# A change to a kernel

A Trainium2 kernel in raw Bass for eight cores. Each change is traced through the code before it is run; then its result is given, and at the end why.

## The inputs

From the reference program:

~~~python
D_MODEL = 1024
BATCH = 32
SEQ = 256
DEPTH = 4
DEC_BATCH = 4
DEC_SEQ = 2048
PAST_LEN = 256
GRID_W = 64
N_MIXERS = 3
D_FF = 4 * D_MODEL
D_RNN = D_MODEL
LRU_BLOCK = 256
N_LRU_BLOCKS = D_RNN // LRU_BLOCK
LRU_CONV_W = 4
LRU_C = 8.0
CONF_CONV_W = 31
NA_HEAD_DIM = 64
NA_HEADS = D_MODEL // NA_HEAD_DIM
NA_WIN_ROWS = 8
NA_WIN_COLS = 16
Q_BLOCK = 128
ATT_SCALE = NA_HEAD_DIM ** -0.5
EPS = 1e-6
N_LRU_LAYERS = (DEPTH + 2) // 3
N_CONV_LAYERS = (DEPTH + 1) // 3
N_NA_LAYERS = DEPTH // 3
F32 = jnp.float32
def setup_inputs(seed: int = 0) -> dict:
    key = jax.random.key(seed)
    ks = iter(jax.random.split(key, 48))
    def nrm(shape, s):
        return jax.random.normal(next(ks), shape, F32) * s
    d = D_MODEL
    u = jax.random.uniform(next(ks), (N_LRU_LAYERS, 2, D_RNN), F32, 0.9, 0.999)
    a_base = u ** (1.0 / LRU_C)
    lru_lambda = jnp.log(a_base) - jnp.log1p(-a_base)
    return {
        'x_prompt': nrm((BATCH, SEQ, d), 1.0),
        'x_sample': nrm((DEC_BATCH, DEC_SEQ, d), 1.0),
        'state_lru': nrm((DEC_BATCH, N_LRU_LAYERS, 2, D_RNN), 0.5),
        'cache_k': nrm((DEC_BATCH, N_NA_LAYERS, PAST_LEN, NA_HEADS, NA_HEAD_DIM), 1.0),
        'cache_v': nrm((DEC_BATCH, N_NA_LAYERS, PAST_LEN, NA_HEADS, NA_HEAD_DIM), 1.0),
        'c': nrm((DEC_BATCH, d), 1.0),
        'c_ctx': nrm((d,), 1.0),
        'w_mod': nrm((DEPTH, d, 6 * d), 0.5 * d ** -0.5),
        'b_mod': nrm((DEPTH, 6 * d), 0.02),
        'w_ff1': nrm((DEPTH, d, D_FF), d ** -0.5),
        'w_ff2': nrm((DEPTH, D_FF, d), D_FF ** -0.5),
        'lru_w_in': nrm((N_LRU_LAYERS, d, 2 * D_RNN), d ** -0.5),
        'lru_conv_w': nrm((N_LRU_LAYERS, LRU_CONV_W, D_RNN), LRU_CONV_W ** -0.5),
        'lru_conv_b': nrm((N_LRU_LAYERS, D_RNN), 0.02),
        'lru_w_a': nrm((N_LRU_LAYERS, 2, N_LRU_BLOCKS, LRU_BLOCK, LRU_BLOCK), LRU_BLOCK ** -0.5),
        'lru_b_a': nrm((N_LRU_LAYERS, 2, D_RNN), 0.02),
        'lru_w_x': nrm((N_LRU_LAYERS, 2, N_LRU_BLOCKS, LRU_BLOCK, LRU_BLOCK), LRU_BLOCK ** -0.5),
        'lru_b_x': nrm((N_LRU_LAYERS, 2, D_RNN), 0.02),
        'lru_lambda': lru_lambda,
        'lru_w_out': nrm((N_LRU_LAYERS, D_RNN, d), D_RNN ** -0.5),
        'conf_w_pw1': nrm((N_CONV_LAYERS, d, 2 * d), d ** -0.5),
        'conf_b_pw1': nrm((N_CONV_LAYERS, 2 * d), 0.02),
        'conf_dw_w': nrm((N_CONV_LAYERS, CONF_CONV_W, d), CONF_CONV_W ** -0.5),
        'conf_dw_b': nrm((N_CONV_LAYERS, d), 0.02),
        'conf_ln_g': 1.0 + nrm((N_CONV_LAYERS, d), 0.02),
        'conf_ln_b': nrm((N_CONV_LAYERS, d), 0.02),
        'conf_w_pw2': nrm((N_CONV_LAYERS, d, d), d ** -0.5),
        'conf_b_pw2': nrm((N_CONV_LAYERS, d), 0.02),
        'na_w_qkv': nrm((N_NA_LAYERS, d, 3 * d), d ** -0.5),
        'na_w_o': nrm((N_NA_LAYERS, d, d), d ** -0.5),
        'na_rpb': nrm((N_NA_LAYERS, NA_HEADS, 2 * NA_WIN_ROWS - 1, 2 * NA_WIN_COLS - 1), 0.1),
        'final_g': 1.0 + nrm((d,), 0.02),
    }
~~~

## The kernel

This version passes the check below. Parts that the changes do not touch are left out, as marked.

~~~python
import numpy as np
from contextlib import ExitStack
import concourse.bass as bass
import concourse.mybir as mybir
from concourse.bass_utils import run_bass_kernel_spmd
F32 = mybir.dt.float32
BF16 = mybir.dt.bfloat16
ALU = mybir.AluOpType
AF = mybir.ActivationFunctionType
T = 2048
D = 1024
NCH = 8
TB = 512
NTB = 4
# ... lines 15 to 19 left out
def _smalls_layout():
    off = {}
    cur = 0
    def add(name, n):
        nonlocal cur
        off[name] = (cur, n)
# ... lines 26 to 57 left out
class Waits:
# ... lines 59 to 61 left out
    def wait_ge(self, sem, value):
        if value > self.held.get(sem.name, 0):
            self.engine.wait_ge(sem, value)
            self.held[sem.name] = value
# ... lines 66 to 70 left out
def att_banks():
    groups = []
    for g in range(4):
# ... lines 74 to 81 left out
        for js in local:
            bank, off = [], 0
            for j in js:
                qs = []
                for i in range(4 * g, 4 * g + 4):
                    lo, hi = max(0, i - 2), min(15, i + 2)
                    if i < 2:
                        lo, hi = 0, 3
                    elif i > 13:
                        lo, hi = 12, 15
# ... lines 92 to 120 left out
    return ADDS[s + 1]
def weight_tiles():
    tiles = []
    for l in range(LAYERS):
# ... lines 125 to 131 stand in the diff
        else:
            tiles += [('qkv', 0, c) for c in range(NCH)]
            tiles += [('wo', 0, hf) for hf in range(2)]
        for g in range(NG):
            tiles += [('ff1', l, 2 * g), ('ff1', l, 2 * g + 1), ('ff2', l, 2 * g), ('ff2', l, 2 * g + 1)]
    return tiles
TILES = weight_tiles()
TILE_AT = {t: n for n, t in enumerate(TILES)}
# ... lines 140 to 145 left out
def build_program():
# ... lines 147 to 153 left out
    w_mod = din('w_mod', [4, D, 6 * D])
# ... lines 155 to 175 left out
    with es:
# ... lines 177 to 186 left out
        cch = sb('cch', [128, 2, 32], F32)
        gb2 = sb('gb2', [128, 8], F32)
        hbias = sb('hbias', [128, 64], F32)
        wm3 = sb('wm3', [128, 64], F32)
        quart = sb('quart', [128, 1], F32)
        scr = sb('scr', [128, 18496], F32)
        ps = es.enter_context(nc.psum_tensor('ps', [128, 8, 512], F32))
        def sem(name):
            return es.enter_context(nc.semaphore(name))
# ... lines 196 to 202 stand in the diff
        s_ldo = sem('ld_o')
        s_sty = [sem('st_y%d' % i) for i in range(4)]
        s_ones, s_scb, s_cexp, s_cch = sem('ones'), sem('scb'), sem('cexp'), sem('cch')
        s_modmm, s_mod = sem('modmm'), sem('mod')
        s_sq, s_stat, s_ln, s_rstd = sem('sq'), sem('stat'), sem('ln'), sem('rstd')
        s_tmp, s_ha, s_hv = sem('tmp'), sem('h_act'), sem('h_dve')
        s_f1, s_relu, s_hid, s_f2, s_fres = sem('f1'), sem('relu'), sem('hid'), sem('f2'), sem('fres')
        s_lrec, s_ltap, s_lcv, s_lg, s_lt = sem('lrec'), sem('ltap'), sem('lcv'), sem('lg'), sem('lt')
        s_lx, s_lb, s_lsc, s_lgm, s_lge = sem('lx'), sem('lb'), sem('lsc'), sem('lgm'), sem('lge')
        s_ly, s_lst, s_lo, s_lres = sem('ly'), sem('lst'), sem('lo'), sem('lres')
        s_stx, s_rla = sem('st_x'), sem('reload_a')
        s_rl = [sem('reload%d' % i) for i in range(4)]
        s_pw1, s_sg, s_zp, s_tw, s_dw, s_yev = sem('pw1'), sem('sg'), sem('zp'), sem('tw'), sem('dw'), sem('yev')
        s_ysq, s_ybf, s_cst, s_cln, s_csq = sem('ysq'), sem('ybf'), sem('cst'), sem('cln'), sem('csq')
        s_cini, s_gb2, s_xb2, s_t1, s_zs = sem('cini'), sem('gb2'), sem('xb2'), sem('t1'), sem('zs')
        s_pw2, s_cres, s_ldt = sem('pw2'), sem('cres'), sem('ld_dwt')
        s_zf = [sem('z_phase%d' % i) for i in range(2)]
        s_zb = [sem('z_back%d' % i) for i in range(4)]
        s_ninit, s_qkv, s_qev, s_kvf, s_kvb = sem('ninit'), sem('qkv'), sem('qev'), sem('kvf'), sem('kvb')
        s_S, s_add, s_exp, s_pv = sem('S'), sem('add'), sem('exp'), sem('pv')
        s_den, s_R, s_on, s_no, s_nres = sem('den'), sem('R'), sem('on'), sem('no'), sem('nres')
        s_out = sem('out')
        def S(name, idx=None):
# ... lines 226 to 231 left out
        def scr_bf16(off, n):
            return scr[:, off:off + n // 2].bitcast(BF16)
# ... lines 234 to 236 left out
        eps_ap = S('eps', 0)
        one_ap = S('one', 0)
        def n_f1(l, g, tb, c):
            return ((l * NG + g) * NTB + tb) * G + c + 1
# ... lines 241 to 247 stand in the diff
                return s_f1, n_f1(l, k // 2, NTB - 1, G - 1)
            if kind == 'ff2':
                return s_f2, n_f2(l, k // 2, NTB - 1, NCH - 1)
            if kind == 'lin':
                return s_lgm, l * 8 + 2 * k + 2
            if kind == 'lax':
                return s_lg, (l * 8 + 4 * k + 4) * 8
            if kind == 'lout':
# ... lines 256 to 265 left out
        def wtile(t):
            return wr[TILE_AT[t] % 4]
        hid = scr_bf16(0, G * T).rearrange("p (c n) -> p c n", c=G)
        rl = [scr_f32(8192 + 512 * i, 512) for i in range(3)]
# ... lines 270 to 276 stand in the diff
        lset = [[xflat[:, 6144 * u + 2048 * i:6144 * u + 2048 * i + 2048] for i in range(3)] for u in range(2)]
        lH = xflat[:, 12288:14336]
# ... lines 279 to 285 stand in the diff
            return u if d == 0 else 1 - u
        def n_unit(j, c, u):
            return (j * 8 + c) * 2 + u
        tw = [scr[:, 576 * i:576 * i + 576].bitcast(BF16)[:, 0:1152].rearrange("p (s n) -> p s n", s=9) for i in range(4)]
        dwtab = scr[:, 2304:3456].rearrange("p (g n) -> p g n", g=32)
        ybf = [scr[:, 3488 + 256 * i:3744 + 256 * i].bitcast(BF16) for i in range(2)]
        ysq = [scr[:, 4000 + 256 * i:4256 + 256 * i].bitcast(BF16) for i in range(2)]
# ... lines 293 to 318 left out
        def h_out(r, tb, c):
            dst = h[:, c, tb * TB:(tb + 1) * TB]
# ... lines 321 to 324 left out
            if r == 5:
                return sqs[tb % 2][:, c, :]
            return h[:, c, tb * TB:(tb + 1) * TB]
        def tensor_program(pe):
# ... lines 329 to 337 stand in the diff
                        mm = pe.matmul(ps[:, bank, col:col + 1], wt[:, k, j * 128:(j + 1) * 128], scb[:, k:k + 1],
                                       start=(k == 0), stop=(k == 7))
                mm.then_inc(s_modmm, 1)
            def h_ready(r, tb):
# ... lines 342 to 351 left out
            def lru(l, j):
                r1, r, base = 2 * l, 2 * l + 1, j * 8
                def win(c):
                    w.wait_ge(*tile_ready(TILE_AT['lin', j, c // 2]))
                    return wtile(('lin', j, c // 2))[:, 0:4096].rearrange("p (k n) -> p k n", k=8)
                def rec(c, off, tb):
                    wt, col = win(c), 256 + c % 2 * 128
                    for k in range(NCH):
                        mm = pe.matmul(psf[:, off + tb * TB:off + (tb + 1) * TB], wt[:, k, col:col + 128],
# ... lines 361 to 373 stand in the diff
                        for t2 in range(2):
                            tb = 2 * lru_half(d, u) + t2
                            for k in range(2):
                                mm = pe.matmul(ps[:, 4 + 2 * (q % 2) + t2, :],
# ... lines 378 to 387 stand in the diff
                        for k in range(NCH):
                            mm = pe.matmul(ps[:, tb, :], wt[:, k, col:col + 128], h[:, k, tb * TB:(tb + 1) * TB],
                                           start=(k == 0), stop=(k == NCH - 1))
                    mm.then_inc(s_lgm, 1)
                for tb in range(3):
                    h_ready(r1, tb)
                    rec(0, 0, tb)
                for tb in range(2):
                    rec(1, 2048, tb)
                h_ready(r1, 3)
                rec(0, 0, 3)
                w.wait_ge(s_ln, r1 * NTB + 4)
# ... lines 400 to 424 stand in the diff
                        v = tb * NCH + oc
                        w.wait_ge(*tile_ready(TILE_AT['lout', j, oc // 4]))
                        if v >= 4:
                            w.wait_ge(s_lres, j * 32 + v - 3)
                        else:
                            w.wait_ge(s_lge, base + 8)
                        for k in range(NCH):
                            w.wait_ge(s_ly, (base + k) * 2 + 2)
# ... lines 433 to 438 left out
            def conf(l):
                r1, r = 2 * l, 2 * l + 1
                for c in range(NCH):
# ... lines 442 to 444 left out
                    for tb in range(NTB):
# ... lines 446 to 450 left out
                        elif i == 3:
                            w.wait_ge(s_ln, r1 * NTB + 4)
                            w.wait_ge(s_mod, mod_base(l) + 4)
# ... lines 454 to 494 left out
            def qkv_out(x):
                c, p = x // 12, x % 12
                wt = wtile(('qkv', 0, c))[:, 0:3072].rearrange("p (k n) -> p k n", k=8)
# ... lines 498 to 506 left out
                else:
                    w.wait_ge(s_mod, mod_base(2) + 4)
# ... lines 509 to 641 left out
        def scalar_program(act):
# ... lines 643 to 662 left out
            def root(r, tb):
# ... lines 664 to 670 left out
                act.activation(out=rstd[tb % 2], in_=ps[:, 6, :], func=AF.Ln, bias=eps_ap,
                               scale=1.0 / D).then_inc(s_ln, 1)
                w.wait_ge(s_ln, i + 1)
                act.activation(out=rstd[tb % 2], in_=rstd[tb % 2], func=AF.Exp, scale=-0.5).then_inc(s_rstd, 1)
# ... lines 675 to 681 stand in the diff
                               scale=mod[:, l, a + 8 + c:a + 9 + c]).then_inc(s_ha, 1)
            def lru(l, j):
                base = j * 8
                ocw, ocb = SM_OFF['lru_cw'][0], SM_OFF['lru_cb'][0]
# ... lines 686 to 718 stand in the diff
                w.wait_ge(s_tmp, (2 * l * NTB + 4) * NCH)
                if j:
# ... lines 721 to 731 stand in the diff
                    if c:
                        w.wait_ge(s_ly, (base + c) * 2)
                    table('gelu_apprx_tanh_and_others')
                    act.activation(out=lG, in_=psf[:, 0:2048], func=AF.Gelu_apprx_tanh).then_inc(s_lge, 1)
                tail(2 * l + 1, True)
            def conf(l):
# ... lines 738 to 740 left out
                for c in range(NCH):
                    for tb in range(NTB):
# ... lines 743 to 746 left out
                        act.activation(out=sg[i % 2], in_=ps[:, (2 * i + 1) % 8, :], func=AF.Sigmoid,
                                       bias=sm[:, ob1 + 8 + c:ob1 + 9 + c]).then_inc(s_sg, 1)
                for g in range(32):
# ... lines 750 to 753 left out
                    act.activation(out=yf(g), in_=ps[:, g % 4, :], func=AF.Identity, bias=db).then_inc(s_yev, 1)
                    if g >= 2:
                        w.wait_ge(s_cst, g - 1)
                    act.activation(out=ysq[g % 2], in_=ps[:, g % 4, :], func=AF.Square, bias=db).then_inc(s_ysq, 1)
                table('natural_log_exp_and_others')
                w.wait_ge(s_cln, 3)
                act.activation(out=crstd, in_=crstd, func=AF.Ln, bias=eps_ap).then_inc(s_csq, 1)
                w.wait_ge(s_csq, 1)
                act.activation(out=crstd, in_=crstd, func=AF.Exp, scale=-0.5).then_inc(s_csq, 1)
                table('silu_and_others')
                for g in range(32):
# ... lines 765 to 767 left out
                    act.activation(out=zst[g % 4], in_=yf(g), func=AF.Silu, bias=sm[:, olb + g:olb + g + 1],
                                   scale=sm[:, olg + g:olg + g + 1]).then_inc(s_zs, 1)
# ... lines 770 to 778 left out
            def denominators(u):
# ... lines 780 to 785 left out
                act.activation(out=R, in_=R, func=AF.Exp, scale=-1.0).then_inc(s_R, 1)
            def attention(l):
# ... lines 788 to 791 left out
                for s in range(NSTEP):
# ... lines 793 to 796 left out
                    if b < 2:
                        w.wait_ge(s_S, s + 1)
                        act.activation(out=PT[s % 3], in_=ps[:, 2 * (s % 2):2 * (s % 2) + 2, :], func=AF.Exp,
                                       bias=sm[:, ocb + 7:ocb + 8]).then_inc(s_exp, 1)
                    else:
# ... lines 802 to 805 left out
                        act.activation(out=PT[s % 3][:, :, 0:n], in_=ps[:, 2 * (s % 2):2 * (s % 2) + 2, 0:n],
                                       func=AF.Exp).then_inc(s_exp, 1)
# ... lines 808 to 848 left out
            act.activation(out=cch[:, 0, :], in_=sm[:, o:o + n], func=AF.Exp, scale=-1.0).then_inc(s_cexp, 1)
            w.wait_ge(s_cexp, 1)
            act.activation(out=cch[:, 0, :], in_=cch[:, 0, :], func=AF.Ln, bias=one_ap).then_inc(s_cexp, 1)
# ... lines 852 to 866 left out
        def vector_program(dve):
            w = Waits(dve)
            def mod_add(l, lo, hi, bank):
                o = SM_OFF['bmod'][0] + l * 48
                dve.tensor_tensor(out=mod[:, l, lo:hi], in0=ps[:, bank, lo:hi], in1=sm[:, o + lo:o + hi],
                                  op=ALU.add).then_inc(s_mod, 1)
            def mod_one(l, a, done):
                w.wait_ge(s_mod, mod_base(l) + done)
                dve.tensor_scalar(out=mod[:, l, a:a + 8], in0=mod[:, l, a:a + 8], scalar1=1.0, scalar2=None,
                                  op0=ALU.add).then_inc(s_mod, 1)
            def times_root(r, tb, c):
# ... lines 878 to 881 left out
                    if n % 2 == 0:
                        w.wait_ge(s_ha, n // 2 + 1)
                    else:
                        w.wait_ge(s_hv, n // 2 + 1)
# ... lines 886 to 892 stand in the diff
                                      op0=ALU.mult, op1=ALU.add).then_inc(s_hv, 1)
            def final(tb, c):
                n = tb * NCH + c
# ... lines 896 to 899 left out
                dve.scalar_tensor_tensor(out=stg[n % 4], in0=xs(c, tb), scalar=sm[:, o + c:o + c + 1],
                                         in1=rstd[tb % 2], op0=ALU.mult, op1=ALU.mult).then_inc(s_out, 1)
            def lru(l, j):
                base, r = j * 8, 2 * l + 1
                ocw, oh0 = SM_OFF['lru_cw'][0], SM_OFF['h0'][0]
# ... lines 905 to 911 stand in the diff
                            (dst[:, :, 0:255], src[:, :, 1:256], sm[:, k0 + 2:k0 + 3]),
                            (dst[:, :, 0:254], src[:, :, 2:256], sm[:, k0 + 3:k0 + 4]),
                            (dst[:, 1:8, 0:1], src[:, 0:7, 255:256], wm3[:, v * 4:v * 4 + 1]),
                            (dst[:, 0:7, 255:256], src[:, 1:8, 0:1], wm3[:, v * 4 + 2:v * 4 + 3]),
                            (dst[:, 0:7, 254:256], src[:, 1:8, 0:2], wm3[:, v * 4 + 3:v * 4 + 4])]
                    for i, (o, x, wt) in enumerate(taps):
                        if i:
                            w.wait_ge(s_lcv, v * 7 + i)
                        dve.scalar_tensor_tensor(out=o, in0=x, scalar=wt, in1=o, op0=ALU.mult, op1=ALU.add).then_inc(s_lcv, 1)
                    w.wait_ge(s_lcv, v * 7 + 6)
                    if c >= 4:
# ... lines 923 to 935 stand in the diff
                        st = A[:, lo + (SEG - 1 if d else 0):lo + HT:SEG]
# ... lines 937 to 942 stand in the diff
                        idx = (j * 2 + d) * 8 + c
                        lo = lru_half(d, u) * HT
                        if u == 0:
                            init = sm[:, oh0 + idx:oh0 + idx + 1]
                        else:
                            w.wait_ge(s_lsc, n * 2)
                            init = lH[:, HT:HT + 1] if d else lH[:, HT - 1:HT]
                        if d == 0:
                            part = slice(lo, lo + HT)
                        else:
# ... lines 953 to 959 stand in the diff
                    for o, x in ((o0, lH[:, SEG - 1:HT:SEG]), (o0 + 4, C[:, HT + SEG - 1:T:SEG]),
                                 (o1, C[:, 0:HT:SEG]), (o1 + 4, lH[:, HT:T:SEG])):
# ... lines 962 to 983 stand in the diff
                        w.wait_ge(s_lo, j * 32 + v + 1)
                        if oc < 3:
                            w.wait_ge(s_rla, 16 * (j + 1))
                        else:
                            w.wait_ge(s_rl[tb], 16 * (j + 1))
                        dve.scalar_tensor_tensor(out=xs(oc, tb), in0=ps[:, v % 4, :], scalar=mod[:, l, 16 + oc:17 + oc],
                                                 in1=xs(oc, tb), op0=ALU.mult, op1=ALU.add).then_inc(s_lres, 1)
                        tail_products(r, tb, oc)
                tail_end(r)
            def conf(l):
                r = 2 * l + 1
                ob1, ob2, omk = SM_OFF['cf_b1'][0], SM_OFF['cf_b2'][0], SM_OFF['mask32'][0]
                def taps(g):
# ... lines 997 to 999 left out
                    dve.tensor_tensor(out=tw[g % 4].rearrange("p s (q c) -> p (s q) c", q=4),
                                      in0=dwtab[:, g, :].unsqueeze(2).to_broadcast([128, 36, 32]),
                                      in1=sm[:, omk:omk + 32].unsqueeze(1).to_broadcast([128, 36, 32]),
                                      op=ALU.mult).then_inc(s_tw, 1)
# ... lines 1004 to 1009 left out
                dve.tensor_tensor(out=gb2[:], in0=mod[:, l, 16:24], in1=sm[:, ob2:ob2 + 8], op=ALU.mult).then_inc(s_gb2, 1)
                for c in range(NCH):
# ... lines 1012 to 1015 left out
                    for tb in range(NTB):
                        i = c * 4 + tb
                        w.wait_ge(s_sg, i + 1)
                        for s2 in range(2):
                            dve.scalar_tensor_tensor(
# ... lines 1021 to 1024 left out
                                op1=ALU.mult).then_inc(s_zp, 1)
                    w.wait_ge(s_zp, c * 12 + 8)
                    dve.tensor_scalar(out=zr[:, 1:32, 0:4], in0=zr[:, 0:31, 64:68], scalar1=m_ap, scalar2=None,
                                      op0=ALU.mult).then_inc(s_zp, 1)
                    dve.tensor_scalar(out=zr[:, 0:31, 68:72], in0=zr[:, 1:32, 4:8], scalar1=m_ap, scalar2=None,
                                      op0=ALU.mult).then_inc(s_zp, 1)
# ... lines 1031 to 1036 left out
                for g in range(32):
# ... lines 1038 to 1043 left out
                    if g % 4 == 0:
                        c = g // 4
                        dve.tensor_scalar(out=xT[:, c, :], in0=xT[:, c, :], scalar1=gb2[:, c:c + 1], scalar2=None,
                                          op0=ALU.add).then_inc(s_xb2, 1)
                w.wait_ge(s_cst, 32)
                dve.tensor_scalar(out=cmean, in0=ps[:, 4, :], scalar1=1.0 / D, scalar2=None, op0=ALU.mult).then_inc(s_cln, 1)
                w.wait_ge(s_cln, 1)
                dve.tensor_tensor(out=crstd, in0=cmean, in1=cmean, op=ALU.mult).then_inc(s_cln, 1)
# ... lines 1052 to 1054 left out
                for g in range(32):
# ... lines 1056 to 1058 left out
                    dve.tensor_tensor(out=yf(g), in0=yf(g), in1=crstd, op=ALU.mult).then_inc(s_t1, 1)
                w.wait_ge(s_xb2, 8)
                for tb in range(NTB):
                    for oc in range(NCH):
                        v = tb * NCH + oc
                        w.wait_ge(s_pw2, v + 1)
                        for s2 in range(2):
                            x = xs(oc, tb)[:, 256 * s2:256 * s2 + 256].rearrange("p (u q) -> p q u", q=4)
                            y = ps[:, v % 4, :].rearrange("p (q s u) -> p s q u", q=4, s=2)[:, s2]
                            dve.scalar_tensor_tensor(out=x, in0=y, scalar=mod[:, l, 16 + oc:17 + oc], in1=x, op0=ALU.mult,
                                                     op1=ALU.add).then_inc(s_cres, 1)
                        tail_products(r, tb, oc)
                tail_end(r)
            def kv_bf16(x):
# ... lines 1073 to 1080 left out
                else:
                    if c >= 2:
                        w.wait_ge(s_pv, (c - 1) * 4 * NB)
                    dst = Va[c % 2][:, 4 * tb:4 * tb + 4, :].rearrange("p t (a f) -> p t a f", a=3)[:, :, 0:3:2, :]
# ... lines 1085 to 1095 left out
            def add_bias(s):
# ... lines 1097 to 1099 left out
                for (j, i0, n, off, pieces) in BANKS[g][b]:
                    for (sl, m, o) in pieces:
                        dst = ps[:, 2 * (s % 2):2 * (s % 2) + 2, o * 128:(o + m) * 128]
                        tt = dve.tensor_tensor(out=dst, in0=dst, in1=Fb[c % 2][:, :, sl * 128:(sl + m) * 128], op=ALU.add)
                tt.then_inc(s_add, 1)
            def normalise(u):
                c, g = u // 4, u % 4
                w.wait_ge(s_R, u + 1)
                if c < NCH - 1:
                    if u >= 4:
                        w.wait_ge(s_sto[g], 16 * c)
                    dst = ost[g]
                else:
                    w.wait_ge(s_qkv, 12 * NCH)
                    dst = h[:, c, g * TB:(g + 1) * TB]
# ... lines 1115 to 1169 left out
            def mlp(l):
                r = 2 * l + 1
                for g in range(NG):
# ... lines 1173 to 1178 left out
                    for tb in range(NTB):
                        for c in range(G):
# ... lines 1181 to 1183 left out
                            dve.tensor_tensor(out=hid[:, c, tb * TB:(tb + 1) * TB], in0=q, in1=q,
                                              op=ALU.mult).then_inc(s_hid, 1)
                    for tb in range(NTB):
                        for oc in range(NCH):
# ... lines 1188 to 1191 left out
                            dve.scalar_tensor_tensor(out=xs(oc, tb), in0=ps[:, 3 + (v - 1) % 3, :],
                                                     scalar=mod[:, l, 40 + oc:41 + oc], in1=xs(oc, tb), op0=ALU.mult,
                                                     op1=ALU.add).then_inc(s_fres, 1)
# ... lines 1195 to 1200 left out
            dve.tensor_scalar(out=cch[:, 1, :], in0=cch[:, 0, :], scalar1=-4.0, scalar2=None,
                              op0=ALU.mult).then_inc(s_cch, 1)
            dve.tensor_scalar(out=cch[:, 0, :], in0=cch[:, 0, :], scalar1=-8.0, scalar2=None,
                              op0=ALU.mult).then_inc(s_cch, 1)
            o = SM_OFF['lru_ba'][0]
            dve.tensor_scalar(out=hbias[:], in0=sm[:, o:o + 64], scalar1=0.5, scalar2=None, op0=ALU.mult).then_inc(s_cch, 1)
            o = SM_OFF['lru_cw'][0]
            dve.tensor_scalar(out=wm3[:], in0=sm[:, o:o + 64], scalar1=m_ap, scalar2=None, op0=ALU.mult).then_inc(s_cch, 1)
            dve.memset(quart[:], 0.25).then_inc(s_cch, 1)
            w.wait_ge(s_cch, 5)
            w.wait_ge(s_modmm, 4)
# ... lines 1212 to 1224 left out
        def gpsimd_program(pool):
            w = Waits(pool)
            def load_tile(n):
                if n >= len(TILES):
                    return
                kind, l, k = TILES[n]
                slot = wr[n % 4]
                k8 = slot[:, 0:4096].rearrange("p (k n) -> p k n", k=8)
                k4 = slot[:, 0:4096].rearrange("p (k n) -> p k n", k=4)
                if n >= 4:
                    w.wait_ge(*tile_done(n - 4))
                s = s_w[n % 4]
                def rows(ap):
                    return ap.rearrange("(k p) n -> p k n", p=128)
                if kind == 'ff1':
                    pool.dma_start(out=k8, in_=rows(w_ff1[l, :, k * 512:(k + 1) * 512])).then_inc(s, 16)
                elif kind == 'ff2':
                    pool.dma_start(out=k4, in_=rows(w_ff2[l, k * 512:(k + 1) * 512, :])).then_inc(s, 16)
                elif kind == 'lin':
                    pool.dma_start(out=k8[:, :, 0:256], in_=rows(lru_w_in[l, :, k * 256:(k + 1) * 256])).then_inc(s, 16)
                    pool.dma_start(out=k8[:, :, 256:512],
                                   in_=rows(lru_w_in[l, :, D + k * 256:D + (k + 1) * 256])).then_inc(s, 16)
                elif kind == 'lax':
                    for i in range(2):
                        m4 = slot[:, 2048 * i:2048 * i + 2048].rearrange("p (k m n) -> p k m n", k=2, m=4)
                        for d in range(2):
                            pool.dma_start(out=m4[:, :, 2 * d, :], in_=rows(lru_w_a[l, d, 2 * k + i])).then_inc(s, 16)
                            pool.dma_start(out=m4[:, :, 2 * d + 1, :], in_=rows(lru_w_x[l, d, 2 * k + i])).then_inc(s, 16)
                elif kind == 'lout':
                    pool.dma_start(out=k8, in_=rows(lru_w_out[l, :, k * 512:(k + 1) * 512])).then_inc(s, 16)
                elif kind == 'pw1':
                    pool.dma_start(out=k8[:, :, 0:256], in_=rows(conf_w_pw1[0, :, k * 256:(k + 1) * 256])).then_inc(s, 16)
                    pool.dma_start(out=k8[:, :, 256:512],
                                   in_=rows(conf_w_pw1[0, :, D + k * 256:D + (k + 1) * 256])).then_inc(s, 16)
                elif kind == 'pw2':
                    pool.dma_start(out=k8, in_=rows(conf_w_pw2[0, :, k * 512:(k + 1) * 512])).then_inc(s, 16)
                elif kind == 'qkv':
                    m3 = slot[:, 0:3072].rearrange("p (k n) -> p k n", k=8)
                    for i in range(3):
                        pool.dma_start(out=m3[:, :, 128 * i:128 * (i + 1)],
                                       in_=rows(na_w_qkv[0, :, i * D + k * 128:i * D + (k + 1) * 128])).then_inc(s, 16)
                elif kind == 'wo':
# ... lines 1267 to 1276 stand in the diff
                        load_tile(n)
            def load_mlp(l):
                n = TILE_AT['ff1', l, 0]
                for g in range(NG):
                    load_tile(n + 4 * g)
                    load_tile(n + 4 * g + 1)
                    if l + 1 < LAYERS and g < 3:
# ... lines 1284 to 1290 left out
                        for i in range(3):
                            load_mod(l + 1, 4 * g + i)
                    load_tile(n + 4 * g + 2)
                    load_tile(n + 4 * g + 3)
                    if l + 1 < LAYERS and g < 3:
                        load_mod(l + 1, 4 * g + 3)
            for cg in range(4):
                load_mod(0, cg)
# ... lines 1299 to 1313 stand in the diff
            load_mixer(1)
            load_mlp(1)
            na0 = TILE_AT['qkv', 0, 0]
            for n in range(4):
                load_tile(na0 + n)
            w.wait_ge(s_f2, n_f2(1, NG - 1, NTB - 1, NCH - 1))
# ... lines 1320 to 1339 left out
        def sync_program(sp):
# ... lines 1341 to 1345 left out
            def reload(j, src):
                w.wait_ge(s_lsc, n_unit(j, 7, 0) * 2 + 2)
                sp.dma_start(out=xT[:, 0:3, :], in_=src[:, 0:3, :]).then_inc(s_rla, 16)
                w.wait_ge(s_ly, (j * 8 + 8) * 2)
# ... lines 1350 to 1354 left out
            sp.dma_start(out=scr[:, 2304:3456], in_=dwt[:, :]).then_inc(s_ldt, 16)
# ... lines 1356 to 1499 left out
    for core in range(8):
# ... lines 1501 to 1531 left out
    for core in range(4):
# ... lines 1533 to 1538 left out
    for core in range(4):
# ... lines 1540 to 1544 left out
~~~

## The check

Each version is built for the chip and then run in the instruction-level simulator with its race detector on. The run must end, and the outputs must be finite and agree with the reference within bounds. A version can fail by a data race, a semaphore race, a deadlock, NaN or inf, wrong values, a read of memory that it has not written, or a refusal by the build. The simulator fills memory that was never written with NaN and refuses most reads of bytes that still belong to an earlier tile. The race detector takes semaphore waits and drains, with what follows from them, as order. Queue order serves between TensorE's matmuls and transposes, except in the row-tile case below; on another engine it does not order a compute instruction's write after an earlier compute instruction's read, whatever the distance. It also counts as data races, when nothing orders them, two engines on one PSUM bank and 32-partition quadrant, reads included; two matmuls from different row tiles of one tiling mode into one bank and quadrant; and two Pool instructions in which different Q7 cores both read or both write the same 16 partitions, the cores being counted from each operand's start partition. A wait on an engine's compute instruction covers its earlier compute instructions. Most reads of SBUF or PSUM bytes last written under another tensor's name are refused, padding included.

## Change 1, to the kernel above

~~~diff
--- before.py
+++ after.py
@@ -125,7 +125,7 @@
         if l % 3 == 0:
             j = l // 3
             tiles += [('lin', j, 0), ('lax', j, 0), ('lin', j, 1), ('lin', j, 2)]
-            tiles += [('lax', j, 1), ('lin', j, 3), ('lout', j, 0), ('lout', j, 1)]
+            tiles += [('lin', j, 3), ('lax', j, 1), ('lout', j, 0), ('lout', j, 1)]
         elif l % 3 == 1:
             tiles += [('pw1', 0, g) for g in range(4)]
             tiles += [('pw2', 0, hf) for hf in range(2)]
@@ -196,7 +196,7 @@
         s_ldx = [sem('ld_x%d' % i) for i in range(4)]
         s_lds, s_ctx, s_sts = sem('ld_smalls'), sem('ld_ctx'), sem('st_state')
         s_ldf = [sem('ld_f%d' % i) for i in range(2)]
-        s_m = [sem('w_mod%d' % i) for i in range(3)]
+        s_m = [sem('w_mod%d' % i) for i in range(4)]
         s_w = [sem('w_slot%d' % i) for i in range(4)]
         s_stkv = [sem('st_kv%d' % i) for i in range(3)]
         s_sto = [sem('st_o%d' % i) for i in range(4)]
@@ -241,7 +241,7 @@
         def n_f2(l, g, tb, oc):
             return ((l * NG + g) * NTB + tb) * NCH + oc + 1
         def mod_base(l):
-            return 0 if l == 0 else 6 + 4 * (l - 1)
+            return 0 if l == 0 else 7 + 4 * (l - 1)
         def tile_done(n):
             kind, l, k = TILES[n]
             if kind == 'ff1':
@@ -270,7 +270,10 @@
         rstd = [scr_f32(9728 + 512 * i, 512) for i in range(2)]
         tmps = [scr_f32(10752 + 512 * i, 512) for i in range(3)]
         wm = [scr_bf16(12288 + 2048 * i, 4096).rearrange("p (k n) -> p k n", k=8) for i in range(3)]
-        wm0 = [scr_bf16(2048 + 2048 * i, 4096).rearrange("p (k n) -> p k n", k=8) for i in range(3)]
+        wm0 = [scr_bf16(o, 4096).rearrange("p (k n) -> p k n", k=8) for o in (2048, 4096, 6144, 12288)]
+        MOD_SLOT = [n if n < 4 else n % 2 if n < 12 else n % 3 for n in range(48)]
+        MOD_READY = [16 * MOD_SLOT[:n + 1].count(MOD_SLOT[n]) for n in range(48)]
+        MOD_PRIOR = [max([i for i in range(n) if MOD_SLOT[i] == MOD_SLOT[n]], default=-1) for n in range(48)]
         stg = [scr_f32(12288 + 512 * i, 512) for i in range(4)]
         HT = T // 2
         xflat = xT[:].rearrange("p c n -> p (c n)")
@@ -279,7 +282,8 @@
         lG = xflat[:, 14336:16384]
         ly = [scr[:, 1024 * c:1024 * c + 1024].bitcast(BF16) for c in range(8)]
         xfb = [scr[:, 8192 + 1024 * i:9216 + 1024 * i].bitcast(BF16) for i in range(4)]
-        xf = [scr[:, 12288 + 2048 * i:14336 + 2048 * i] for i in range(3)]
+        xfr = [scr[:, o:o + 2048] for o in (12288, 14336, 16384, 6144)]
+        xf = [xfr[c % 4] for c in range(7)] + [xfr[0]]
         psf = ps[:].rearrange("p b n -> p (b n)")
         GATES = [(0, 0), (0, 1), (1, 0), (1, 1)]
         def lru_half(d, u):
@@ -329,9 +333,9 @@
             w = Waits(pe)
             def mod_tile(l, cg, bank):
                 n = l * 12 + cg
-                w.wait_ge(s_m[n % 3], 16 * (n // 3 + 1))
+                w.wait_ge(s_m[MOD_SLOT[n]], MOD_READY[n])
                 w.wait_ge(s_mod, mod_base(l) if l else 0)
-                wt = wm[n % 3] if l else wm0[n % 3]
+                wt = wm[MOD_SLOT[n]] if l else wm0[MOD_SLOT[n]]
                 for j in range(4):
                     col = cg * 4 + j
                     for k in range(8):
@@ -361,13 +365,14 @@
                                        h[:, k, tb * TB:(tb + 1) * TB], start=(k == 0), stop=(k == NCH - 1))
                     if tb == NTB - 1:
                         mm.then_inc(s_lrec, 1)
-                def units(c, u):
+                def units(c, u, products=(0, 1, 2, 3)):
                     n = c // 2
                     w.wait_ge(*tile_ready(TILE_AT['lax', j, n // 2]))
                     w.wait_ge(s_lcv, (base + 2 * n + 2) * 7)
                     wax = wtile(('lax', j, n // 2))[:, n % 2 * 2048:n % 2 * 2048 + 2048].rearrange(
                         "p (k m n) -> p k m n", k=2, m=4)
-                    for q, (g, d) in enumerate(GATES):
+                    for q in products:
+                        g, d = GATES[q]
                         i = n_unit(j, c, u) * 4 + q
                         if i % 64 >= 2:
                             w.wait_ge(s_lt, i - 1)
@@ -378,10 +383,12 @@
                                                wax[:, k, 2 * d + g, c % 2 * 128:(c % 2 + 1) * 128],
                                                xfb[(2 * n + k) % 4][:, tb * TB:(tb + 1) * TB], start=(k == 0), stop=(k == 1))
                         mm.then_inc(s_lg, 1)
+                def ahead(c):
+                    return {0: [3], 1: [4], 2: [5], 3: [6], 5: [7]}.get(c, [])
                 def gate(c):
-                    if c + 2 < NCH:
-                        w.wait_ge(s_lcv, (base + c + 2) * 7 + 6)
-                    else:
+                    for a in ahead(c):
+                        w.wait_ge(s_lcv, (base + a) * 7 + 6)
+                    if c:
                         w.wait_ge(s_lge, base + c)
                     wt, col = win(c), c % 2 * 128
                     for tb in range(NTB):
@@ -400,25 +407,34 @@
                 rec(1, 2048, 2)
                 w.wait_ge(s_mod, mod_base(l) + (4 if l else 2))
                 rec(1, 2048, 3)
+                w.wait_ge(s_lcv, base * 7 + 6)
+                for tb in range(NTB):
+                    rec(2, 0, tb)
                 units(0, 0)
                 for c in range(NCH):
-                    units(c, 1)
-                    if c + 2 < NCH:
+                    units(c, 1, (0, 1))
+                    for a in ahead(c):
                         if c == 0:
-                            w.wait_ge(s_lcv, base * 7 + 6)
+                            w.wait_ge(s_lcv, (base + 2) * 7 + 6)
                         else:
                             w.wait_ge(s_lge, base + c)
                         if l == 0 and c:
-                            w.wait_ge(s_mod, 2 + min(c, 3))
-                        for tb in range(NTB):
-                            rec(c + 2, 0, tb)
+                            w.wait_ge(s_mod, 2 + min(c, 4))
+                        rec(a, 0, 0)
+                        rec(a, 0, 1)
+                    units(c, 1, (2,))
+                    for a in ahead(c):
+                        rec(a, 0, 2)
+                    units(c, 1, (3,))
+                    for a in ahead(c):
+                        rec(a, 0, 3)
                     if c + 1 < NCH:
                         units(c + 1, 0)
                     gate(c)
-                    if l == 0 and c < 3:
+                    if l == 0 and c < 4:
                         w.wait_ge(s_lge, c + 1)
-                        for cg in range(4 + 3 * c, min(7 + 3 * c, 12)):
-                            mod_tile(0, cg, 0)
+                        mod_tile(0, 4 + 2 * c, 0)
+                        mod_tile(0, 5 + 2 * c, 0)
                 wout = [wtile(('lout', j, i))[:, 0:4096].rearrange("p (k n) -> p k n", k=8) for i in range(2)]
                 for tb in range(NTB):
                     for oc in range(NCH):
@@ -675,7 +691,7 @@
             def shift(r, tb, c):
                 i = (r * NTB + tb) * NCH + c
                 l, a = r // 2, 24 * (r % 2)
-                w.wait_ge(s_mod, mod_base(l) + (2 if r == 0 else 6 if l == 0 else 4))
+                w.wait_ge(s_mod, mod_base(l) + (2 if r == 0 else 7 if l == 0 else 4))
                 w.wait_ge(s_tmp, i + 1)
                 act.activation(out=h_out(r, tb, c), in_=h_in(r, tmps[i % 3]), func=AF.Identity,
                                bias=mod[:, l, a + c:a + c + 1],
@@ -686,33 +702,43 @@
                 def tap(c):
                     v, off = base + c, 2048 if c == 1 else 0
                     w.wait_ge(s_lrec, v + 1)
-                    if c >= 3:
-                        w.wait_ge(s_lb, n_unit(j, c - 3, 1) * 4 + 1)
-                    act.activation(out=xf[c % 3], in_=psf[:, off:off + 2048], func=AF.Identity,
+                    prior = 4 if c == 7 else c - 4
+                    if prior >= 0:
+                        w.wait_ge(s_lb, n_unit(j, prior, 1) * 4 + 1)
+                    act.activation(out=xf[c], in_=psf[:, off:off + 2048], func=AF.Identity,
                                    bias=sm[:, ocb + v:ocb + v + 1],
                                    scale=sm[:, ocw + v * 4 + 1:ocw + v * 4 + 2]).then_inc(s_ltap, 1)
-                def unit(c, u):
+                def tanh(c, u, q):
                     A, B, C = lset[u]
+                    n, (g, d) = n_unit(j, c, u), GATES[q]
+                    lo, idx, b0 = lru_half(d, u) * HT, (j * 2 + d) * 8 + c, 2048 + 1024 * (q % 2)
+                    w.wait_ge(s_lg, n * 4 + q + 1)
+                    act.activation(out=(B if g else A)[:, lo:lo + HT], in_=psf[:, b0:b0 + HT], func=AF.Tanh, scale=0.5,
+                                   bias=hbias[:, 32 * g + idx:32 * g + idx + 1]).then_inc(s_lt, 1)
+                def decay(c, u, i, d):
+                    A, B, C = lset[u]
+                    lo, idx = lru_half(d, u) * HT, (j * 2 + d) * 8 + c
+                    w.wait_ge(s_lt, n_unit(j, c, u) * 4 + 2)
+                    act.activation(out=(A if i else C)[:, lo:lo + HT], in_=A[:, lo:lo + HT], func=AF.Exp,
+                                   scale=cch[:, i, idx:idx + 1], bias=cch[:, i, idx:idx + 1]).then_inc(s_lx, 1)
+                def unit(c, u, extra=()):
+                    C = lset[u][2]
                     n = n_unit(j, c, u)
                     if c:
                         w.wait_ge(s_lsc, n_unit(j, c - 1, u) * 2 + 2)
                     table('exp_and_others')
-                    for q, (g, d) in enumerate(GATES):
-                        lo = lru_half(d, u) * HT
-                        idx = (j * 2 + d) * 8 + c
-                        w.wait_ge(s_lg, n * 4 + q + 1)
-                        b0 = 2048 + 1024 * (q % 2)
-                        act.activation(out=(B if g else A)[:, lo:lo + HT], in_=psf[:, b0:b0 + HT], func=AF.Tanh, scale=0.5,
-                                       bias=hbias[:, 32 * g + idx:32 * g + idx + 1]).then_inc(s_lt, 1)
+                    tanh(c, u, 0)
+                    tanh(c, u, 1)
                     if c and u:
                         w.wait_ge(s_ly, (base + c) * 2)
-                    w.wait_ge(s_lt, n * 4 + 2)
-                    for i, dst in ((0, C), (1, A)):
-                        for d in range(2):
-                            lo = lru_half(d, u) * HT
-                            idx = (j * 2 + d) * 8 + c
-                            act.activation(out=dst[:, lo:lo + HT], in_=A[:, lo:lo + HT], func=AF.Exp,
-                                           scale=cch[:, i, idx:idx + 1], bias=cch[:, i, idx:idx + 1]).then_inc(s_lx, 1)
+                    decay(c, u, 0, 0)
+                    decay(c, u, 0, 1)
+                    tanh(c, u, 2)
+                    tanh(c, u, 3)
+                    for a in extra:
+                        tap(a)
+                    decay(c, u, 1, 0)
+                    decay(c, u, 1, 1)
                     table('sqrt_and_others')
                     w.wait_ge(s_lx, n * 5 + 2)
                     act.activation(out=C, in_=C, func=AF.Sqrt, scale=-0.25, bias=quart[:]).then_inc(s_lx, 1)
@@ -721,11 +747,10 @@
                     w.wait_ge(s_stx, 64)
                 tap(0)
                 tap(1)
+                tap(2)
                 unit(0, 0)
                 for c in range(NCH):
-                    unit(c, 1)
-                    if c + 2 < NCH:
-                        tap(c + 2)
+                    unit(c, 1, {0: [3], 1: [4], 2: [5], 3: [6], 5: [7]}.get(c, []))
                     if c + 1 < NCH:
                         unit(c + 1, 0)
                     w.wait_ge(s_lgm, base + c + 1)
@@ -886,7 +911,7 @@
                 dve.tensor_tensor(out=tmps[i % 3], in0=xs(c, tb), in1=rstd[tb % 2], op=ALU.mult).then_inc(s_tmp, 1)
                 if c % 2:
                     l, a = r // 2, 24 * (r % 2)
-                    w.wait_ge(s_mod, mod_base(l) + (2 if r == 0 else 6 if l == 0 else 4))
+                    w.wait_ge(s_mod, mod_base(l) + (2 if r == 0 else 7 if l == 0 else 4))
                     w.wait_ge(s_tmp, i + 1)
                     dve.tensor_scalar(out=h_out(r, tb, c), in0=h_in(r, tmps[i % 3]),
                                       scalar1=mod[:, l, a + 8 + c:a + 9 + c], scalar2=mod[:, l, a + c:a + c + 1],
@@ -905,7 +930,7 @@
                 def conv(c):
                     v, off = base + c, 2048 if c == 1 else 0
                     src = psf[:, off:off + 2048].rearrange("p (s w) -> p s w", s=8)
-                    dst = xf[c % 3].rearrange("p (s w) -> p s w", s=8)
+                    dst = xf[c].rearrange("p (s w) -> p s w", s=8)
                     k0 = ocw + v * 4
                     w.wait_ge(s_ltap, v + 1)
                     taps = [(dst[:, :, 1:256], src[:, :, 0:255], sm[:, k0:k0 + 1]),
@@ -923,13 +948,15 @@
                         w.wait_ge(s_lg, n_unit(j, c // 2 * 2 - 3, 1) * 4 + 4)
                     elif c >= 2:
                         w.wait_ge(s_ha, (2 * l * NTB + 4) * 4)
-                    dve.tensor_copy(out=xfb[c % 4], in_=xf[c % 3]).then_inc(s_lcv, 1)
-                def unit(c, u):
+                    dve.tensor_copy(out=xfb[c % 4], in_=xf[c]).then_inc(s_lcv, 1)
+                def times_x(c, u):
+                    A, B, C = lset[u]
+                    w.wait_ge(s_lt, n_unit(j, c, u) * 4 + 4)
+                    dve.scalar_tensor_tensor(out=B, in0=B, scalar=1.0, in1=xf[c], op0=ALU.add,
+                                             op1=ALU.mult).then_inc(s_lb, 1)
+                def gated(c, u):
                     A, B, C = lset[u]
                     n = n_unit(j, c, u)
-                    w.wait_ge(s_lt, n * 4 + 4)
-                    dve.scalar_tensor_tensor(out=B, in0=B, scalar=1.0, in1=xf[c % 3], op0=ALU.add,
-                                             op1=ALU.mult).then_inc(s_lb, 1)
                     w.wait_ge(s_lx, n * 5 + 5)
                     for d in range(2):
                         lo = lru_half(d, u) * HT
@@ -937,6 +964,9 @@
                         dve.tensor_scalar(out=st, in0=st, scalar1=m_ap, scalar2=None, op0=ALU.mult).then_inc(s_lb, 1)
                     w.wait_ge(s_lb, n * 4 + 1)
                     dve.tensor_tensor(out=B, in0=B, in1=C, op=ALU.mult).then_inc(s_lb, 1)
+                def scans(c, u):
+                    A, B, C = lset[u]
+                    n = n_unit(j, c, u)
                     out = C if u else lH
                     w.wait_ge(s_lb, n * 4 + 4)
                     for d in range(2):
@@ -953,7 +983,7 @@
                             part = slice(lo + HT - 1, lo - 1 if lo else None, -1)
                         dve.tensor_tensor_scan(out=out[:, part], data0=A[:, part], data1=B[:, part], initial=init,
                                                op0=ALU.mult, op1=ALU.add).then_inc(s_lsc, 1)
-                def finish(c):
+                def both(c):
                     v, C = base + c, lset[1][2]
                     w.wait_ge(s_lsc, n_unit(j, c, 1) * 2 + 2)
                     o0, o1 = (j * 16 + c) * 8, (j * 16 + 8 + c) * 8
@@ -962,22 +992,34 @@
                         dve.tensor_copy(out=stt[:, o:o + 4], in_=x).then_inc(s_lst, 1)
                     w.wait_ge(s_lst, v * 4 + 4)
                     dve.tensor_tensor(out=C, in0=lH, in1=C, op=ALU.add).then_inc(s_ly, 1)
+                def times_gate(c):
+                    v = base + c
                     w.wait_ge(s_ly, v * 2 + 1)
                     w.wait_ge(s_lge, v + 1)
-                    dve.tensor_tensor(out=ly[c], in0=C, in1=lG, op=ALU.mult).then_inc(s_ly, 1)
+                    dve.tensor_tensor(out=ly[c], in0=lset[1][2], in1=lG, op=ALU.mult).then_inc(s_ly, 1)
                 conv(0)
                 conv(1)
+                conv(2)
+                times_x(0, 0)
                 for c in range(NCH):
-                    unit(c, 0)
-                    if c + 2 < NCH:
-                        conv(c + 2)
-                    unit(c, 1)
-                    finish(c)
-                    if l == 0 and c < 3:
-                        w.wait_ge(s_modmm, min(7 + 3 * c, 12))
-                        mod_add(0, 16 + 12 * c, min(28 + 12 * c, 48), 0)
+                    gated(c, 0)
+                    if c:
+                        times_gate(c - 1)
+                    scans(c, 0)
+                    if l == 0 and 1 <= c < 5:
+                        w.wait_ge(s_modmm, 4 + 2 * c)
+                        mod_add(0, 8 + 8 * c, 16 + 8 * c, 0)
+                    times_x(c, 1)
+                    for a in {0: [3], 1: [4], 2: [5], 3: [6], 5: [7]}.get(c, []):
+                        conv(a)
+                    gated(c, 1)
+                    scans(c, 1)
+                    both(c)
+                    if c + 1 < NCH:
+                        times_x(c + 1, 0)
+                times_gate(NCH - 1)
                 if l == 0:
-                    mod_one(0, 32, 5)
+                    mod_one(0, 32, 6)
                 for tb in range(NTB):
                     for oc in range(NCH):
                         v = tb * NCH + oc
@@ -1267,10 +1309,10 @@
                     pool.dma_start(out=k8, in_=rows(na_w_o[0, :, k * 512:(k + 1) * 512])).then_inc(s, 16)
             def load_mod(l, cg):
                 n = l * 12 + cg
-                if n >= 3:
-                    w.wait_ge(s_modmm, n - 2)
-                pool.dma_start(out=(wm if l else wm0)[n % 3], in_=w_mod[l, :, cg * 512:(cg + 1) * 512].rearrange(
-                    "(k p) n -> p k n", p=128)).then_inc(s_m[n % 3], 16)
+                if MOD_PRIOR[n] >= 0:
+                    w.wait_ge(s_modmm, MOD_PRIOR[n] + 1)
+                pool.dma_start(out=(wm if l else wm0)[MOD_SLOT[n]], in_=w_mod[l, :, cg * 512:(cg + 1) * 512].rearrange(
+                    "(k p) n -> p k n", p=128)).then_inc(s_m[MOD_SLOT[n]], 16)
             def load_mixer(l):
                 for n in range(TILE_AT['ff1', l, 0]):
                     if l == 0 or n > TILE_AT['ff2', l - 1, 2 * NG - 1]:
@@ -1299,15 +1341,14 @@
             load_tile(0)
             load_tile(1)
             load_tile(2)
-            for cg in range(4, 7):
+            load_mod(0, 4)
+            load_mod(0, 5)
+            load_tile(3)
+            load_mod(0, 6)
+            load_mod(0, 7)
+            load_tile(4)
+            for cg in range(8, 12):
                 load_mod(0, cg)
-            load_tile(3)
-            load_mod(0, 7)
-            load_mod(0, 8)
-            load_mod(0, 9)
-            load_tile(4)
-            load_mod(0, 10)
-            load_mod(0, 11)
             for n in range(5, 8):
                 load_tile(n)
             load_mlp(0)
~~~

### Trace

1. Hunks in diff order.
 - `weight_tiles`: 'lin' 3 becomes tile 4 and 'lax' 1 becomes tile 5.
 - `s_m`: four semaphores. `mod_base`: 7 for layer 1, so layer 0 has one more mod increment.
 - `wm0`: offsets 2048, 4096, 6144 and 12288 of `scr`, with new tables `MOD_SLOT`, `MOD_READY`, `MOD_PRIOR`.
 - `xf`: eight entries over four buffers, the fourth at 6144.
 - `mod_tile`: reads by slot table. `units`: takes a subset of products. `ahead`, `gate`: new look-ahead and waits.
 - PE loop: rec(2) before the loop, recs interleaved, mod tiles 4+2c and 5+2c for c<4, into bank 0.
 - Scalar: `shift` constant 7, `tap`, split `tanh`/`decay`, taps inside `unit`.
 - Vector: `conv`, `times_x`, `gated`, `scans`, `both`, `times_gate`; four mod_adds for c=1..4, each of 8 columns.
 - Pool: `load_mod` by table, new load order.

2. Slot tables. For n=0..3 the slots are 0..3. For n=4..11 they are 0,1,0,1,0,1,0,1. From n=12 on it is n%3. `MOD_PRIOR[4]`=0, [6]=4, [8]=6, [10]=8, [11]=9, [12]=10. `MOD_READY[8]`: slot 0 has been used by 0,4,6,8, so 64. Each load waits `s_modmm >= prior+1`, and the matmul of a tile waits for that slot's full count, so two DMAs never share one semaphore in flight. This part agrees.

3. Mod counts. Two increments come before the loop (PE waits on 2 for layer 0), four come from c=1..4, and `mod_one(0, 32, 6)` gives the seventh. `mod_base`=7 agrees. Columns at c=1 are 16:24, from tiles 4 and 5 (`s_modmm` 6); at c=4 they are 40:48, from tiles 10 and 11 (12). These agree too.

4. Could Pool's load order deadlock? Tile 4 waits for tile 0's `s_lgm` 2, so gate(1); mods 8 and 9 wait for `s_modmm` 7 and 8 (after gate(1)); mods 10 and 11 wait for 9 and 10 (after gate(2)); tile 5 waits for `s_lg` 32, which units(3,1) completes. PE needs tile 4 in rec(6) at c=3 and tile 5 in units(4,0), after units(3,1). Nothing here waits on itself.

5. `xf` reuse. xf[3] is `scr[6144:8192]`, formerly wm0[2], read by mod tile 2 only. tap(3) waits for a later PE increment (`s_lrec`), and that covers tile 2. xf[0] at 12288 meets wm0[3], mod tile 3, under the same cover. xf[3] also overlies ly[6] and ly[7]; its last reader is times_x(3,1), and the vector engine waits on later `s_lb` values in gated before times_gate(6). xf[7] reuses 12288 after chunk 4, with `prior = 4`. Closed.

6. Next, `wm0` against `ly`. `ly[c]` is `scr[:, 1024c:1024c+1024]`. wm0[0] covers 2048:4096, which is ly[2] and ly[3]; wm0[1] covers 4096:6144, which is ly[4] and ly[5]. Slot 0 serves tiles 4, 6, 8 and 10, slot 1 tiles 5, 7, 9 and 11. Tiles 8 and 9 are multiplied after gate(2), tiles 10 and 11 after gate(3). Is the write of ly[2] ordered after tile 8's read?

7. PE at c=2: `gate(2)`, then `w.wait_ge(s_lge, 3)`, then `mod_tile(0, 8, 0)`, which reads wm0[0]. Vector at c=3: `gated(3, 0)`, then `times_gate(2)`, which waits `s_ly` 5 and `s_lge` 3 and writes `ly[2]`, bytes of `scr[2048:3072]`. The wait that would cover tile 8, `w.wait_ge(s_modmm, 4 + 2 * c)` = 10, comes only after `scans(3, 0)`, later in the same iteration.

8. Could an earlier vector wait cover tile 8 indirectly? gated(3,0) waits on `s_lx` and `s_lb` for unit (3,0). Its gate products come from PE `units(3, 0)`, issued before `gate(2)`; scalar runs unit(3,0) before Gelu of chunk 2. `s_lge` 3 is the very event that releases both sides. So nothing from PE after gate(2) is awaited before ly[2] is written. Vector write and PE weight read of the same SBUF bytes are unordered, and no data dependence hides it.

9. Tile 10 makes it worse. Pool starts its DMA into wm0[0] once `s_modmm` reaches 9, with no wait on `s_ly`, so the DMA write and the ly[2] write are also unordered. At c=4, times_gate(3) writes ly[3] after `s_lge` 4 while PE's tile 10 reads wm0[0] after the same `s_lge` 4. With the old order (three tiles after each of gates 0 and 1, the last two after gate 2 in slots 1 and 2) slot 0 was last read for tile 9 after gate(1), with mod_add at c=1 waiting before ly[2]; the new tables lose that.

10. Bank 0. At c=4 `ahead(4)` is empty, so the wait `s_mod >= 2 + min(c, 4)` is not issued. PE's gate(4) waits for `s_lge` 4 and writes bank 0, where tiles 10 and 11 have their 8 columns, still to be read by mod_add(0, 40, 48, 0) after scans(4,0). PE's units(5,0) needs scalar's tanh of (5,0), which waits for `s_lsc` of scans(4,0), not for the mod_add that follows them. So gate(4) against that vector read is a second unordered pair, in PSUM. At c=1, 2, 3 the `s_mod` wait sits before rec and closes it.

11. Remaining: conv(2) before the loop uses banks 0-3, free once conv(0) has finished (`s_lcv` 6 waited). Rec(3) waits for `base+2` at count 6. Legal operands are unchanged in kind; no new space beyond `scr`.

12. Weighing. Steps 7 and 8 give an unordered write of ly[2] against tile 8's read on every schedule, in layer 0 at c=2/3. Step 9 adds a DMA write over the same bytes, and step 10 adds a PSUM pair. All these are data races; wrong values would follow from them, but the detector should meet the race first. No deadlock was found. The forecast is a data race.

Verdict before the run: it fails with a data race (chance of passing: 3 in 100).

### Result

The version failed with a data race.

~~~text
RaceCondition: Single-core race (core 0)
WRITE(scr) without proper synchronization with prior op READ(scr) which is PE instruction #689, but this WRITE is only synchronized with PE instructions through #688.
Prior Instruction I-832 :  PE Matmult out=[dt.float32@ps_set+32:[[4096, 128], [1, 1]]] in=[dt.bfloat16@scb_set:[[8, 128], [1, 1]], dt.bfloat16@scr_set+4096:[[36992, 128], [1, 128]]] start_tensor_calc=True stop_tensor_calc=False tile_size=(128, 128) tile_position=(0, 0) 
Current Instruction I-23768 : DVE TensorTensor out=[dt.bfloat16@scr_set+4096:[[36992, 128], [1, 2048]]] in=[dt.float32@xT_set+10240:[[16384, 128], [1, 2048]], dt.float32@xT_set+14336:[[16384, 128], [1, 2048]]] op=AluOpType.mult  update:S[ly]++1
~~~

## Trying a fix

Step 7 found it: PE #689 is tile 8's first matmul (`ps_set+32`, weights at bf16 offset 4096, `wm0[0]`), and DVE I-23768 is `times_gate(2)` writing `ly[2]`. Steps 9 and 10 hold too. The repair tried here takes both an earlier wait, for tile 8, and another slot for tile 10, since in this order ly[2] is written before tile 10 can run.

~~~diff
--- before.py
+++ after.py
@@ -272,5 +272,5 @@
         wm = [scr_bf16(12288 + 2048 * i, 4096).rearrange("p (k n) -> p k n", k=8) for i in range(3)]
         wm0 = [scr_bf16(o, 4096).rearrange("p (k n) -> p k n", k=8) for o in (2048, 4096, 6144, 12288)]
-        MOD_SLOT = [n if n < 4 else n % 2 if n < 12 else n % 3 for n in range(48)]
+        MOD_SLOT = [n if n < 4 else n % 2 if n < 10 else 1 if n < 12 else n % 3 for n in range(48)]
         MOD_READY = [16 * MOD_SLOT[:n + 1].count(MOD_SLOT[n]) for n in range(48)]
         MOD_PRIOR = [max([i for i in range(n) if MOD_SLOT[i] == MOD_SLOT[n]], default=-1) for n in range(48)]
@@ -1004,10 +1004,10 @@
                 for c in range(NCH):
                     gated(c, 0)
+                    if l == 0 and 1 <= c < 5:
+                        w.wait_ge(s_modmm, 4 + 2 * c)
+                        mod_add(0, 8 + 8 * c, 16 + 8 * c, 0)
                     if c:
                         times_gate(c - 1)
                     scans(c, 0)
-                    if l == 0 and 1 <= c < 5:
-                        w.wait_ge(s_modmm, 4 + 2 * c)
-                        mod_add(0, 8 + 8 * c, 16 + 8 * c, 0)
                     times_x(c, 1)
                     for a in {0: [3], 1: [4], 2: [5], 3: [6], 5: [7]}.get(c, []):
@@ -1348,7 +1348,9 @@
             load_mod(0, 7)
             load_tile(4)
-            for cg in range(8, 12):
+            for cg in range(8, 11):
                 load_mod(0, cg)
-            for n in range(5, 8):
+            load_tile(5)
+            load_mod(0, 11)
+            for n in range(6, 8):
                 load_tile(n)
             load_mlp(0)
~~~

Tile 8 is read before `ly[2]` is written; tiles 9, 10 and 11 share slot 1, whose bytes `ly[4]` takes only after `s_modmm` 12. `mod_add` now precedes `scans(c, 0)`, so the tanh of (5,0) orders gate(4) after it. The new risk is a deadlock: tile 11's load waits for tile 10's matmul, after `units(4, 0)`, hence `load_tile(5)` goes first. Left-out waits around layer 1's mod loads remain a smaller risk. Chance of passing: 85 in 100.

The patched version passed the check.

The run confirms that the patched order ends without a race or deadlock; no chip ran it. The patch cures the fault. It gives up the two-slot alternation at the end: tile 11's load now waits for tile 10's matmul. DVE also waits for `s_modmm` before `times_gate` and `scans` at c=1 and 2, where `ly[0]` and `ly[1]` share no bytes with `wm0`. The slot hunk and the moved `mod_add` were not tested apart.

## Why change 1 failed

The rule is the check's: only waits, drains and what follows from them order DVE's write of `ly[2]` after PE's read of the same bytes. A release of both by `s_lge` 3 does not. Before the change, slot 0's last use was tile 9, and `w.wait_ge(s_modmm, min(7 + 3 * c, 12))`, 10 at c=1, came before `ly[2]`.

On hardware the result could be wrong: the Trainium skill's page "Trainium Architecture — The Big Picture" calls unsynchronised access by engines to one memory a real hazard. This was not run on a chip.

The trace in hindsight. Steps 6 to 8 decided it, and they hold.

The failing run does not settle step 9 (tile 10's DMA, and its read against `ly[3]`) or step 10 (`gate(4)` against `mod_add(0, 40, 48, 0)` in bank 0). By the code both stand in the failing version. The patched version has neither. Tile 10 sits in slot 1, away from `ly[2]` and `ly[3]`. The c=4 `mod_add` now precedes `scans(4, 0)`; scalar waits for those scans before tanh (5,0), and PE's `units(5, 0)` waits for that tanh through `s_lt` before `gate(4)`. No `s_mod` wait was added there; the wait on the scans covers the vector engine's earlier `mod_add`.

To carry over. When a change alters which slot a tile uses or moves its matmuls later, list every other buffer over those bytes. Check that its first write is ordered after the tile's load and last read, by a wait, a drain or a chain of them, at the place where these now stand.
